# A change to a kernel

A Trainium2 kernel in raw Bass. Each change is traced through the code before it is run; then its result is given, and at the end why.

## The inputs

From the reference program:

~~~python
D_MODEL = 1024
BATCH = 1
SEQ = 128
DEPTH = 2
DEC_BATCH = 1
DEC_SEQ = 512
PAST_LEN = 128
GRID_W = 64
HEAD_DIM = 64
MLA_HEADS = 6
MLA_Q_LORA = 256
MLA_KV_LORA = 128
MLA_NOPE = 64
MLA_ROPE = 32
MLA_V = 64
NA_HEADS = 4
NA_WIN_ROWS = 8
NA_WIN_COLS = 16
GQA_HEADS = 6
GQA_KV_HEADS = 2
MIX_W = MLA_HEADS * MLA_V + NA_HEADS * HEAD_DIM + GQA_HEADS * HEAD_DIM
D_FF = -(-8 * D_MODEL // (3 * 256)) * 256
ROPE_THETA = 10000.0
Q_BLOCK = 128
EPS = 1e-6
NEG_INF = -1e30
OFF_CKV = MLA_Q_LORA
OFF_KROPE = OFF_CKV + MLA_KV_LORA
OFF_NA = OFF_KROPE + MLA_ROPE
OFF_GQA = OFF_NA + 3 * NA_HEADS * HEAD_DIM
OFF_GK = OFF_GQA + GQA_HEADS * HEAD_DIM
OFF_GV = OFF_GK + GQA_KV_HEADS * HEAD_DIM
IN_COLS = OFF_GV + GQA_KV_HEADS * HEAD_DIM
kernel_name = 'hybrid_mla_natten_gqa_diffusion_step'
~~~

The reference program's inputs, by name, type and shape:

~~~text
x_prompt: float32 [1, 128, 1024]
x_sample: float32 [1, 512, 1024]
cache_mla_ckv: float32 [1, 2, 128, 128]
cache_mla_krope: float32 [1, 2, 128, 32]
cache_na_k: float32 [1, 2, 128, 4, 64]
cache_na_v: float32 [1, 2, 128, 4, 64]
cache_gqa_k: float32 [1, 2, 128, 2, 64]
cache_gqa_v: float32 [1, 2, 128, 2, 64]
c: float32 [1, 1024]
c_ctx: float32 [1024]
w_ada: float32 [2, 1024, 6144]
b_ada: float32 [2, 6144]
norm_mix_g: float32 [2, 1024]
norm_ffn_g: float32 [2, 1024]
w_in: float32 [2, 1024, 1824]
mla_q_norm_g: float32 [2, 256]
mla_kv_norm_g: float32 [2, 128]
w_q_up: float32 [2, 256, 576]
w_kv_up: float32 [2, 128, 768]
na_rpb: float32 [2, 4, 15, 31]
gqa_q_norm_g: float32 [2, 64]
gqa_k_norm_g: float32 [2, 64]
w_out: float32 [2, 1024, 1024]
w_gate: float32 [2, 1024, 2816]
w_up: float32 [2, 1024, 2816]
w_down: float32 [2, 2816, 1024]
final_norm_g: float32 [1024]
~~~

## The kernel

This version passes the check below. Parts that the changes do not touch are left out, as marked.

~~~python
from contextlib import ExitStack
import concourse.bass as bass
from concourse import mybir
F32 = mybir.dt.float32
F32R = mybir.dt.float32r
ALU = mybir.AluOpType
ACT = mybir.ActivationFunctionType
AX = mybir.AxisListType
P = 128
DM = 1024
KD = DM // P
LAT, CTX, T = 512, 128, 640
HALF = T // 2
NT = T // P
DEPTH = 2
EPS = 1e-6
GRID_W, ROWS = 64, 8
OFF_CKV, OFF_KR, OFF_G = 256, 384, 416
G_K = OFF_G + 384
G_V = OFF_G + 512
OFF_NA = G_V + 128
# ... lines 22 to 28 left out
NADA = 48
ADA1 = 16
RING1, RING2 = 8, 3
BY_PE = 10
FIRST = list(range(BY_PE, ADA1))
GATE = list(range(40, NADA))
REST = list(range(ADA1, GATE[0]))
REST_AT = [0, 0, 5, 10, 15, 20, 24]
NEXT = list(range(ADA1)) + GATE
THREE = (3, 5, 7, 10)
AHEAD = [NEXT[2 * b - 2 + sum(t < b for t in THREE):2 * b + sum(t <= b for t in THREE)] if b else [] for b in range(FB)]
ORDER = [list(range(BY_PE, NADA)), NEXT + REST]
# ... lines 41 to 86 left out
def schedule():
# ... lines 88 to 119 left out
    for t in range(NT):
        extra[2 * (25 + 2 * t)].append(("G1", t))
        extra[2 * (26 + 2 * t)].append(("G2", t))
    for t in range(4):
        for j in range(4):
            extra[2 * (28 + 4 * t + j)].append(("GR", t, j))
# ... lines 126 to 138 left out
            order.append(("TP", k // 10 - 1))
        order += extra[2 * n]
        if 0 <= k < len(trans):
            order.append(trans[k])
        if prompt:
            order.append(("OF", k // 10 - 1))
        order += extra[2 * n + 1]
    order += [("OL", NP - 1), ("OP", NP - 1)]
    return order
SCHED = schedule()
HEAD0 = [("M",) + s for s in prep_steps(0)]
MISC = [s[1:] for s in HEAD0 + SCHED if s[0] == "M"]
MISC_AT = {s: n for n, s in enumerate(MISC)}
NM = len(MISC)
# ... lines 153 to 159 stand in the diff
    return {"Qa": 4, "Qb": 5}.get(what, 7) if g == 0 else 7
def latent_bank(e):
    return {0: 1, 1: 3, 2: 6, 3: 1}[e]
def query_bank(n):
    return 1 + 2 * (n % 2)
def kind_of_pair(pair):
    return HEADS[2 * pair][0]
def v_at(pair):
    return pair if pair < 2 else pair - 3
def last_t_of(g):
    return T_AT[("T", g, 4)]
def build(nc, a, out):
    ctx = ExitStack()
    with ctx:
        def sem(name):
            return ctx.enter_context(nc.semaphore(name))
        def sb(name, shape, dt=F32, scope=ctx):
            return scope.enter_context(nc.sbuf_tensor(name, shape, dt))
        x = sb("x", [P, KD, T])
        s0 = ExitStack()
        pT3 = sb("pT3", [P, 2, 512], F32R, s0)
        still = sb("still", [P, 512], F32R, s0)
        s0.close()
        ada_w = sb("ada_w", [P, 2, DM])
        mod = sb("mod", [P, DEPTH, NADA, 2])
        coef = sb("coef", [P, 2, KD, 2])
        s16 = ExitStack()
        junk_f = sb("junk_f", [P, 2 * T], mybir.dt.bfloat16, s16)
        s16.close()
        rstd = sb("rstd", [P, T])
# ... lines 190 to 193 left out
        b_ada = sb("b_ada", [P, DEPTH, NADA])
        norm_g = sb("norm_g", [P, DEPTH, 2, KD])
        fin_g = sb("fin_g", [P, KD])
        qn_g = sb("qn_g", [P, DEPTH, 2])
        s15 = ExitStack()
        silu_f = sb("silu_f", [P, 2, DM], F32, s15)
        s15.close()
# ... lines 201 to 208 left out
        rope = sb("rope", [P, 4, 2, 96])
# ... lines 210 to 216 left out
        s1 = ExitStack()
# ... lines 218 to 223 left out
        s1.close()
        s7 = ExitStack()
        ada_n = sb("ada_n", [P, BY_PE // 2, KD, 2 * P], F32, s7)
        s7.close()
        s12 = ExitStack()
        hT_f = sb("hT_f", [P, KD, 2, T], F32, s12)
        s12.close()
        hT = sb("hT", [P, KD, 2, T], F32R)
        s13 = ExitStack()
        hS1 = sb("hS1", [P, 4, 4, HALF], F32R, s13)
        hS2 = sb("hS2", [P, 4, 4, HALF], F32R, s13)
        act2 = sb("act2", [P, 2, 2, T], F32R, s13)
        wlo = sb("wlo", [P, 14, 512], F32R, s13)
        whi = sb("whi", [P, 14, 512], F32R, s13)
        dlo = sb("dlo", [P, 2, DM], F32R, s13)
        dhi = sb("dhi", [P, 2, DM], F32R, s13)
        s13.close()
        s14 = ExitStack()
        hS1_f = sb("hS1_f", [P, 4, 4, HALF], F32, s14)
        h_all = sb("h_all", [P, 4, 4, HALF], F32, s14)
        sb("pad_act2", [P, 2, 2, T], F32, s14)
        wraw = sb("wraw", [P, 14, 512], F32, s14)
# ... lines 246 to 251 stand in the diff
        sq = sb("sq", [P, 2, T], F32, s2)
        ada_w1 = sb("ada_w1", [P, RING1 - RING2, DM], F32, s2)
        sb("pad_z", [P, NT * IN_COLS - 6 * T - (RING1 - RING2) * DM], F32, s2)
        silu_c = sb("silu_c", [P, 2, DM], F32, s2)
        s2.close()
        s9 = ExitStack()
        sb("pad_s", [P, 4 * T], F32, s9)
        sq4 = sb("sq4", [P, 4, T], F32, s9)
        s9.close()
        s3 = ExitStack()
        sb("pad_a", [P, 6 * T], F32, s3)
        wo_raw = sb("wo_raw", [P, 2, KD, P], F32, s3)
        wo = sb("wo", [P, 2, 2, KD, P], F32R, s3)
        s3.close()
# ... lines 266 to 268 left out
        s4 = ExitStack()
# ... lines 270 to 273 left out
        ada_wq = sb("ada_wq", [P, RING2 - 2, DM], F32, s4)
        s4.close()
# ... lines 276 to 292 left out
        cond_in = sem("cond_in")
# ... lines 294 to 302 left out
        ada_done = sem("ada_done")
# ... lines 304 to 338 left out
        g_norm = sem("g_norm")
        g_roped = sem("g_roped")
# ... lines 341 to 360 left out
        pT_hi = sem("pT_hi")
        pT_ready = sem("pT_ready")
# ... lines 363 to 398 left out
        dots = sem("dots")
# ... lines 400 to 411 left out
            v = V[:, pair % 2, q, t0:t0 + n, :]
            return bass.AP(tensor=v.tensor, offset=v.offset, ap=[list(v.ap[0]), [192, n], [128, 2], [1, 64]])
        def v_sources(g, q):
            kind, h = HEADS[g]
            pair = g // 2
            res = []
            for slot in range(2):
                c0 = NA_V + 64 * (h + slot) if kind == "na" else G_V + 64 * ((h + slot) // 3)
                cc = 64 * (h + slot) if kind == "na" else 64 * ((h + slot) // 3)
                cache = vc_na if kind == "na" else vc_g
                d0 = 128 * slot
                res.append((V[:, pair % 2, q, 0:NT, d0:d0 + 64], z[:, 0:NT, c0:c0 + 64], V[:, pair % 2, 0, 0:NT, d0:d0 + 64]))
                res.append((V[:, pair % 2, q, 5, d0:d0 + 64], cache[:, cc:cc + 64], V[:, pair % 2, 0, 5, d0:d0 + 64]))
            return res
# ... lines 426 to 450 stand in the diff
            return ([u - lag] if u >= lag else []) + (list(range(UNITS - lag, UNITS)) if u == UNITS - 1 else [])
        def reciprocals(ve, l, u):
            for w in in_flight(u, 2):
                ve.wait_ge(exp_done, l * UNITS + w + 1)
                ve.reciprocal(rinv[:, w:w + 1], rsum[:, w:w + 1]).then_inc(rinv_ready, 1)
        def window(eng, l, h):
            v = a["rpb"][l, h, :]
            src = bass.AP(tensor=v.tensor, offset=v.offset, ap=[[15, 16], [1, 8], [1, WIN]])
            eng.dma_start(win[:, 0:WIN], src).then_inc(win_in if h else win_first, 16)
        def norm_unit(po, l, u):
            g, i = u // 5, u % 5
            kind = HEADS[g][0]
            if i == 4:
                t = probs_p[:, g % 4, :]
# ... lines 465 to 480 left out
        def first_piece(hf_):
            return rstd[:, hf_ * HALF:(hf_ + 1) * HALF]
# ... lines 483 to 486 left out
        def _(sp):
            def quarters(l, m, b, after):
                src = a["gate_q" if m == 0 else "up_q"][l, b]
# ... lines 490 to 493 left out
                sp.dma_start(wraw[:, s + A11:s + S2 + 1], src[0].unsqueeze(1).broadcast_to([P, 3, 512])).then_inc(quarter_in[m], 16)
                if after is not None:
                    sp.wait_ge(product_ps[m], after + 6)
                sp.dma_start(wraw[:, s + S1:s + A22 + 1], src[3].unsqueeze(1).broadcast_to([P, 2, 512])).then_inc(quarter_in[m], 16)
# ... lines 498 to 500 left out
            def ada_load(l, t):
                dst, arrived, _, _ = ada_slot(l, t)
                before = slot_users(l, t)
                if before:
                    m, u = before[-1]
                    sp.wait_ge(dots, 2 * dot_at(m, u) + 2)
                sp.dma_start(dst, a["w_adaT"][l, t * P:(t + 1) * P, :]).then_inc(arrived, 16)
# ... lines 508 to 512 left out
            for l in range(DEPTH):
                if l == 0:
# ... lines 515 to 521 left out
                    sp.dma_start(silu_c[:], a["cond"].unsqueeze(0).broadcast_to([P, 2, DM])).then_inc(cond_in, 16)
                    ada_load(0, FIRST[0])
                    ada_load(0, FIRST[1])
                    x_load(0)
                    ada_n_load(1)
                    ada_load(0, FIRST[2])
                    x_load(1)
                    ada_load(0, FIRST[3])
                    ada_n_load(2)
                    ada_load(0, FIRST[4])
# ... lines 532 to 534 left out
                    ada_load(0, FIRST[5])
# ... lines 536 to 542 left out
                if l:
                    sp.wait_ge(y_ps, l * XD)
                    sp.wait_ge(silu_done, 2)
                    sp.dma_start(silu_c[:], silu_f[:]).then_inc(cond_in, 16)
                    sp.wait_ge(dots, 2 * dot_at(l, NEXT[-1]) + 2)
                    sp.wait_ge(cond_in, 48)
# ... lines 549 to 557 left out
                for c in range(1, IC):
# ... lines 559 to 562 left out
                    for t in REST[REST_AT[c]:REST_AT[c + 1]]:
                        ada_load(l, t)
                sp.wait_ge(wq_ready, l + 1)
                sp.wait_ge(dots, 2 * dot_at(l, REST[-1]) + 2)
                sp.dma_start(wkv_raw[:], a["w_kv_up"][l]).then_inc(wkv_in, 16)
                tile = NT - 1
                sp.wait_ge(z_done, l * IC * NT + IC * NT)
                window(sp, l, 0)
                for name, c0, w in (("o_kr", OFF_KR, 32), ("o_nak", NA_K, 256), ("o_nav", NA_V, 256), ("o_gv", G_V, P)):
                    sp.dma_start(out[name][l], z[:, tile, c0:c0 + w]).then_inc(kv_out, 16)
                sp.wait_ge(c_norm, l * NT + NT)
                sp.dma_start(out["o_ckv"][l], z[:, tile, OFF_CKV:OFF_KR]).then_inc(norm_out, 16)
                for s in SCHED:
                    if s == ("G2", NT - 1):
                        sp.wait_ge(g_norm, l * NT + NT)
                        sp.dma_start(out["o_gk"][l], z[:, tile, G_K:G_V]).then_inc(norm_out, 16)
                sp.wait_ge(misc_done, l * NM + NM)
# ... lines 580 to 585 stand in the diff
                    sp.dma_start(wo_raw[:, o % 2], a["w_out"][l, :, o * P:(o + 1) * P]
# ... lines 587 to 606 stand in the diff
                        ada_load(l + 1, t)
                ahead(1, False)
                sp.wait_ge(gu_ps, l * 8 + 8)
                quarters(l, 1, 1, None)
                for b in range(1, FB):
                    n = l * QB + b - 1
                    sp.wait_ge(y_ps, l * XD + KD + KD * b)
                    down_load(l, b)
                    ahead(b, True)
                    if b + 1 < FB:
                        quarters(l, 0, b + 1, 7 * n)
                        quarters(l, 1, b + 1, 7 * n)
                        ahead(b + 1, False)
            for k in range(KD):
# ... lines 621 to 623 left out
            sp.wait_ge(kv_out, DEPTH * 64)
            sp.wait_ge(norm_out, DEPTH * 32)
        @block.tensor
        def _(pe):
# ... lines 628 to 637 left out
            def spread_rstd(n):
                pe.wait_ge(rstd5_ready, n + 1)
                for t in range(NT):
                    m = pe.matmul(ps[:, 6 + t // 4, (t % 4) * P:(t % 4 + 1) * P], rstd5[:, t:t + 1].broadcast_to([P, P]), ident[:],
# ... lines 642 to 646 left out
            def end_norm(n):
                pe.wait_ge(acc_pool, n // 2 * (POOLED - 1))
                pe.wait_ge(x_done, n // 2 * XD - 2)
                token_sums(n, rstd, True, False)
# ... lines 651 to 656 left out
                if n < 2 * DEPTH:
# ... lines 658 to 662 left out
            prev7 = [None]
            def take7(l):
                done, per_layer, n = prev7[0]
                pe.wait_ge(done, l * per_layer + n)
            def misc_step(l, what, g):
# ... lines 668 to 677 left out
                if what in ("Qa", "Qb"):
                    if kind == "mla" and g == 4:
                        pe.wait_ge(q_roped, 8 * l + 8)
                    if kind == "gqa" and what == "Qa" and h == 0:
                        pe.wait_ge(g_roped, l * 4 + 4)
                        settled(pe, passed_pe)
                if what == "Qa" or (what == "Ka" and kind != "mla") or what in ("Qb", "QKb"):
                    ts_ = range(4) if what in ("Qa", "Ka") else [4]
                    for t in ts_:
                        o0 = (t % 4) * P
                        if kind == "mla":
                            m = pe.transpose(ps[0:96, 7, o0:o0 + P], qm[:, t, h * 96:(h + 1) * 96], ident[:])
                            if what == "QKb" and h < 2:
                                m = pe.transpose(ps[0:96, 7, P:2 * P], z[:, t, OFF_KR - 64:OFF_G], ident[:])
                        else:
                            qc = (NA_Q if kind == "na" else OFF_G) + 64 * h
                            kc = NA_K + 64 * h if kind == "na" else G_K + 64 * (h // 3)
                            c0 = kc if what == "Ka" else qc
                            if kind == "gqa" and what == "Ka" and h == 0 and t == 0:
                                pe.wait_ge(g_roped, l * 4 + 4)
                                pe.wait_ge(g_norm, l * NT + NT)
# ... lines 699 to 710 left out
                elif what == "Kpe":
                    for t in range(4):
                        m = pe.transpose(ps[0:96, bank, t * P:(t + 1) * P], z[:, t, OFF_KR - 64:OFF_G], ident[:])
                else:
                    tiles = [0, 1, 2, 3] if what == "Va" else [4, 5]
                    for n, t in enumerate(tiles):
# ... lines 717 to 721 left out
                if bank == 7:
                    prev7[0] = (misc_done, NM, MISC_AT[(what, g)] + 1)
# ... lines 724 to 758 left out
            for l in range(DEPTH):
                if l == 0:
# ... lines 761 to 764 left out
                    token_sums(0, rstd, True, True).then_inc(ss_done, 1)
# ... lines 766 to 773 left out
                for c in range(IC):
                    pe.wait_ge(wi_ready, l * IC + c + 1)
                    if c == 0:
                        for k in range(KD):
                            pe.wait_ge(h_ready, l * 2 * KD + k + 1)
                            for t in range(NT):
                                m = split_mm(ps[:, t, 0:ICW], hT[:, k, 0, t * P:(t + 1) * P], hT[:, k, 1, t * P:(t + 1) * P],
                                             wi[:, 0, 0, k, :], wi[:, 0, 1, k, :], k == 0, k == KD - 1)
                                if k == KD - 1:
                                    m.then_inc(z_ps, 1)
                        continue
                    for t in range(NT):
                        n = c * NT + t
                        if n >= 6:
                            pe.wait_ge(z_done, l * IC * NT + n - 5)
                        for k in range(KD):
                            m = split_mm(ps[:, n % 6, 0:ICW], hT[:, k, 0, t * P:(t + 1) * P], hT[:, k, 1, t * P:(t + 1) * P],
# ... lines 791 to 797 stand in the diff
                for e in range(3):
                    latents(l, e)
                pe.wait_ge(still_set, l + 1)
                keep_busy(2, 6)
                pending = []
                def flush(keep):
                    while len(pending) > keep:
                        pending.pop(0)()
                for s in SCHED:
                    if s[0] == "S":
                        _, g, i = s
                        kind = HEADS[g][0]
                        u, gb, kb = S_AT[s], g % 2, key_slot(g)[0]
                        if g == 4 and i == 0:
# ... lines 812 to 844 left out
                    elif s[0] == "T":
# ... lines 846 to 865 left out
                        def pv(g=g, mt=mt, n=n, a0=a0, a1=a1):
                            pair, slot = g // 2, g % 2
                            if slot == 0 and mt == 0:
# ... lines 869 to 879 left out
                            lh, ll = (V[:, pair % 2, q, vt, 64 * slot:64 * slot + P] for q in range(2))
                            m = split_mm(ps[:, 6, c0:c1], lh, ll, pT_at(n, 0, c0, c1), pT_at(n, 1, c0, c1),
                                         slot == 0 and mt == 0, False)
                            m.then_inc(pv_done, 1)
                        pending.append(pv)
                    elif s[0] == "TP":
# ... lines 886 to 889 left out
                        for slot in range(2):
                            m = pe.transpose(ps[:, 4 + n % 2, slot * P:(slot + 1) * P], probs_p[:, (2 * pair + slot) % 4, :], ident[:])
                        m.then_inc(pT_ps, 1)
                        flush(1)
                        def pvp(pair=pair, n=n):
                            pe.wait_ge(pT_ready, l * TS + n + 1)
                            take7(l)
                            for slot in range(2):
                                lh, ll = (V[:, pair % 2, q, 4, 64 * slot:64 * slot + P] for q in range(2))
                                c0, c1 = slot * P, (slot + 1) * P
                                m = split_mm(ps[:, 7, 0:P], lh, ll, pT_at(n, 0, c0, c1), pT_at(n, 1, c0, c1),
                                             slot == 0, slot == 1)
                            m.then_inc(pv_done, 1)
                            prev7[0] = (o_ready, 2 * NP, 2 * pair + 2)
# ... lines 904 to 935 left out
                token_sums(n, rstd, True, False)
# ... lines 937 to 971 left out
                def products(m, n):
                    for i, (bank, slot, name, start) in enumerate(PRODUCTS):
# ... lines 974 to 984 left out
                        for k in range(4):
                            cols = slice(k * P, (k + 1) * P)
                            i_ = split_mm(ps[:, 4 * m + bank, 0:HALF], whi[:, 7 * m + slot, cols], wlo[:, 7 * m + slot, cols],
# ... lines 988 to 1055 left out
        def _(sc):
# ... lines 1057 to 1072 left out
            def rms(n):
                sc.wait_ge(ss_done, n + 1)
                sums = ps[:, NORM_BANK[n], 0:2 * NT].rearrange("p (t a) -> p t a", a=2)[:, :, 0]
                sc.activation(rms5[:], sums, ACT.Sqrt, scale=1.0 / DM, bias=eps[:]).then_inc(rms_ready, 1)
# ... lines 1077 to 1174 left out
            for l in range(DEPTH):
                if l == 0:
# ... lines 1177 to 1181 left out
                    sc.wait_ge(cond_in, 16)
# ... lines 1183 to 1202 left out
                    for dst, src in ((rope, a["rope"]), (mask, a["mask"])):
# ... lines 1204 to 1208 left out
                def g_square(t, squares):
                    if t:
                        sc.wait_ge(gstat, l * NT + t)
                    sc.activation(squares, z[:, t, OFF_G:G_V], ACT.Square).then_inc(gsq, 1)
# ... lines 1213 to 1217 left out
                for c in range(IC):
# ... lines 1219 to 1232 left out
                    if c == 3:
                        sc.wait_ge(z_done, l * IC * NT + 2 * NT)
                        for t in range(NT):
                            sc.activation(rstd[:, 0:256], z[:, t, 0:256], ACT.Square, accum_out=stat[:, t, 0:1]).then_inc(act_own, 1)
                            sc.wait_ge(act_own, l * 2 * NT + 2 * t + 1)
                            i = sc.activation(rstd[:, 0:P], z[:, t, OFF_CKV:OFF_KR], ACT.Square, accum_out=stat[:, t, 1:2])
# ... lines 1239 to 1241 left out
                        for t in range(NT):
                            g_square(t, rstd[:, 0:512])
# ... lines 1244 to 1301 left out
                for o in range(1, KD):
# ... lines 1303 to 1307 left out
                    if o == 1 and l + 1 < DEPTH:
                        sc.wait_ge(cond_in, 32)
                        sc.activation(silu_f[:], silu_f[:], ACT.Silu).then_inc(silu_done, 1)
# ... lines 1311 to 1400 left out
                if l + 1 < DEPTH:
# ... lines 1402 to 1407 left out
        def _(ve):
# ... lines 1409 to 1412 left out
            def ada(l, t):
                w, arrived, count, n = ada_slot(l, t)
                ve.wait_ge(arrived, count)
                for q in range(2):
                    own = 2 * n + q
                    if l == 0 or t in REST:
                        banks = ps[:, 6:8, :] if t in REST else ps[:, 0:2, :]
                        junk, after, c = banks.rearrange("p a b -> p (a b)"), own, silu_c if t < GATE[0] else silu_f
                    else:
                        junk, after, c = junk_f[:, 0:DM], own, silu_f
                    if after:
                        ve.wait_ge(dots, after)
                    i = ve.scalar_tensor_tensor(out=junk, in0=w, scalar=1.0, in1=c[:, q], op0=ALU.mult,
                                                op1=ALU.mult, accum_out=mod[:, l, t, q:q + 1])
                    i.then_inc(dots, 1)
            def ada_bias(l, t0, t1):
                ve.wait_ge(dots, 2 * dot_at(l, t1 - 1) + 2)
                ve.tensor_tensor(mod[:, l, t0:t1, :], mod[:, l, t0:t1, :],
                                 b_ada[:, l, t0:t1].unsqueeze(2).broadcast_to([P, t1 - t0, 2]), ALU.add).then_inc(ada_done, 1)
            def coefs(l, nrm):
                t0 = 24 * nrm + 8
                ve.wait_ge(ada_done, 2 * l + nrm + 1)
                ve.scalar_tensor_tensor(out=coef[:, nrm], in0=mod[:, l, t0:t0 + KD, :], scalar=1.0,
                                        in1=norm_g[:, l, nrm, :].unsqueeze(2).broadcast_to([P, KD, 2]),
                                        op0=ALU.add, op1=ALU.mult).then_inc(coef_done, 1)
            def add_square(l, k):
                ve.wait_ge(sq_ready, (2 * l + 1) * KD + k + 1)
                if k == 1:
                    ve.tensor_tensor(rstd[:], sq[:, 0], sq[:, 1], ALU.add).then_inc(acc_dve, 1)
                elif k >= 2:
                    ve.wait_ge(acc_dve, l * (KD - 2) + k - 1)
                    ve.tensor_tensor(rstd[:], rstd[:], sq[:, k % 2], ALU.add).then_inc(acc_dve, 1)
# ... lines 1445 to 1548 left out
            for l in range(DEPTH):
                if l == 0:
                    ve.wait_ge(silu_done, 1)
                    for n, t in enumerate(FIRST):
                        if n == 5:
                            inverse(2 * l)
                            wi_split(l, 0)
                        ada(l, t)
                        for k in {2: (1, 2, 3), 3: (4, 5, 6, 7)}.get(n, ()):
                            ve.wait_ge(sq_ready, k + 1)
                            if k == 1:
                                ve.tensor_tensor(rstd[:], sq[:, 0], sq[:, 1], ALU.add).then_inc(acc_first, 1)
                            else:
                                ve.wait_ge(acc_first, k - 1)
                                ve.tensor_tensor(rstd[:], rstd[:], sq[:, k % 2], ALU.add).then_inc(acc_first, 1)
                else:
                    inverse(2 * l)
                def g_sum(t, squares):
                    ve.wait_ge(gsq, l * NT + t + 1)
                    ve.tensor_reduce(stat[:, t, 2:10], squares.rearrange("p (h d) -> p h d", h=8), AX.X, ALU.add).then_inc(gstat, 1)
# ... lines 1569 to 1577 stand in the diff
                        ve.wait_ge(cstat_rms, 2 * l + 2)
                        ve.reciprocal(stat[:, :, 2:10], stat[:, :, 2:10]).then_inc(cstat, 1)
                        ve.wait_ge(cstat, 2 * l + 2)
                    ve.tensor_tensor(zg, zg, stat[:, t, 2:10].unsqueeze(2).broadcast_to([P, 8, 64]), ALU.mult).then_inc(dve_own, 1)
                def g_gain(t):
                    ve.wait_ge(dve_own, l * NT + t + 1)
                    ve.tensor_tensor(z[:, t, OFF_G:G_V], z[:, t, OFF_G:G_V], g8[:], ALU.mult).then_inc(g_norm, 1)
                if l == 0:
                    ve.wait_ge(const_in, 16 * 5)
                    ve.wait_ge(ada_n_ps, BY_PE // 2)
                    ve.tensor_tensor(mod[:, 0, 0:BY_PE, :], ps[:, 3, 0:2 * BY_PE].rearrange("p (t q) -> p t q", q=2),
                                     b_ada[:, 0, 0:BY_PE].unsqueeze(2).broadcast_to([P, BY_PE, 2]), ALU.add)
                    ada_bias(l, BY_PE, ADA1)
                    coefs(l, 0)
                modulated(l, 0)
                for c in range(1, IC):
                    wi_split(l, c)
                    if c == IC - 1:
# ... lines 1596 to 1598 left out
                        for t in range(NT):
                            g_sum(t, rstd[:, 0:512])
                        g_mean()
                    if l and c == 2:
                        ve.wait_ge(cond_in, 48)
                    for t in REST[REST_AT[c]:REST_AT[c + 1]]:
                        ada(l, t)
                    if c == 4:
                        ve.wait_ge(wqk_hi, 3 * l + 1)
                        lo(wq[:, :, 1, :], wq_raw[:], wq[:, :, 0, :]).then_inc(wq_ready, 1)
                ve.wait_ge(cstat_rms, 2 * l + 1)
                ve.reciprocal(stat[:, :, 0:2], stat[:, :, 0:2]).then_inc(cstat, 1)
                ve.wait_ge(cstat, 2 * l + 1)
                ve.wait_ge(small_in, (l + 1) * 160)
                for t in range(NT):
# ... lines 1614 to 1624 stand in the diff
                cached_keys(l, 0)
                for what, g in MISC[:3]:
                    misc_lo_part(l, what, g)
                for s in SCHED:
                    if s[0] == "S":
                        _, g, i = s
                        kind = HEADS[g][0]
                        u = S_AT[s]
                        bk = 2 * (u % 2)
                        ve.wait_ge(s_ready, l * UNITS + u + 1)
                        if kind == "na" and i < 4:
                            w = (NA_M[i][1] - NA_M[i][0] + 2) * P
                            ve.wait_ge(bias_ready, l * 16 + 4 * g + i + 1)
                            ve.tensor_tensor_reduce(out=ps[:, bk, 0:w], in0=ps[:, bk, 0:w],
                                                    in1=bias_h[:, g % 2, UNIT_OFF[i]:UNIT_OFF[i] + w], scale=-1.0, scalar=HUGE,
                                                    op0=ALU.add, op1=ALU.min, accum_out=negmax[:, u:u + 1]).then_inc(max_ready, 1)
                        else:
                            src = ps[:, bk, 0:P] if i == 4 else ps[:, bk:bk + 2, 0:HALF]
# ... lines 1643 to 1648 stand in the diff
                            c0, c1 = 0, 2 * P
                        else:
                            a0, a1 = na_range(s[2]) if HEADS[s[1]][0] == "na" else (0, 3)
                            c0, c1 = a0 * P, (a1 + 1) * P
                        ve.wait_ge(pT_hi, l * TS + n + 1)
                        lo(pT_at(n, 1, c0, c1), ps[:, 4 + n % 2, c0:c1], pT_at(n, 0, c0, c1)).then_inc(pT_ready, 1)
                    elif s[0] in ("OL", "OP"):
                        o = PAIR_TILE[s[1]]
                        part, bank, c0, c1 = (0, 6, 0, LAT) if s[0] == "OL" else (1, 7, LAT, T)
                        ve.wait_ge(o_hi, l * 2 * NP + 2 * s[1] + part + 1)
                        lo(hT[:, o, 1, c0:c1], ps[:, bank, 0:c1 - c0], hT[:, o, 0, c0:c1]).then_inc(o_ready, 1)
                    elif s[0] == "CL" or s[0] == "CT":
                        latents_lo(l, s[1])
                    elif s[0] == "C":
                        cached_keys(l, s[1])
                    elif s[0] == "M":
                        misc_lo_part(l, *s[1:])
                    elif s[0] == "WO":
                        wo_split(0)
                    elif s[0] == "WK":
                        ve.wait_ge(wqk_hi, 3 * l + 3)
                        lo(wkv[:, 1], wkv_raw[:], wkv[:, 0])
                        lo(ckvT[:, 1, LAT:640], kc_mla[:], ckvT[:, 0, LAT:640]).then_inc(wkv_ready, 1)
                    elif s[0] == "V":
                        g = s[1]
                        ve.wait_ge(v_hi, l * NV + v_at(g // 2) + 1)
# ... lines 1675 to 1683 stand in the diff
                    if o == 1 and l == 0:
                        ve.wait_ge(silu_done, 2)
                        ada(l, GATE[0])
                    if o >= 1:
                        residual(l, l * XD + o, o - 1, 2 + 2 * ((o - 1) % 3), 2)
                    if o >= 4:
                        add_square(l, o - 3)
                    if o >= 1 and l == 0:
                        ada(l, GATE[o])
                def first_lo(e):
                    ve.wait_ge(first_hi, 3 * l + e + 1)
                    g = (slice(7, 11), slice(11, 14), slice(S4, S4 + 1))[e]
                    lo(wlo[:, g], wraw[:, g], whi[:, g]).then_inc(first_ready, 1)
                first_lo(0)
                ve.wait_ge(dots, 2 * dot_at(l, NADA - 1) + 2)
                ve.tensor_tensor(mod[:, l, GATE[0]:NADA, :], mod[:, l, GATE[0]:NADA, :],
                                 b_ada[:, l, GATE[0]:NADA].unsqueeze(2).broadcast_to([P, KD, 2]), ALU.add)
# ... lines 1701 to 1813 left out
                def ahead(b, i):
                    if l + 1 < DEPTH:
# ... lines 1816 to 1854 left out
                if l + 1 < DEPTH:
                    ada_bias(l + 1, 0, ADA1)
                    coefs(l + 1, 0)
                    wi_split(l + 1, 0)
            inverse(2 * DEPTH)
            ve.wait_ge(rstd_ready, 2 * DEPTH + 1)
# ... lines 1861 to 1864 left out
        def _(po):
            def rotate_step(j, own, n, d, view, cos, sin, tmp):
                w = d // 4
                halves = view.rearrange("p h (a b w) -> p h a b w", a=2, b=2)
                s4 = sin.rearrange("p (a b w) -> p a b w", a=2, b=2)
                t4 = tmp.rearrange("p h (a b w) -> p h a b w", a=2, b=2)
                if j < 2:
                    return po.tensor_tensor(t4[:, :, :, j, :], halves[:, :, :, 1 - j, :],
                                            s4[:, :, j, :].unsqueeze(1).broadcast_to([P, n, 2, w]), ALU.mult).then_inc(pool_own, 1)
                if j == 2:
                    po.wait_ge(pool_own, own + 2)
                    return po.tensor_tensor(view, view, cos.unsqueeze(1).broadcast_to([P, n, d]), ALU.mult).then_inc(pool_own, 1)
                po.wait_ge(pool_own, own + 3)
                return po.tensor_tensor(view, view, tmp, ALU.add)
            def rotate(*turn):
                for j in range(4):
                    i = rotate_step(j, *turn)
                return i
            OWN = 3 * 12
            po.memset(ones[:], 1.0).then_inc(ones_set, 1)
            po.memset(eps[:], EPS).then_inc(ones_set, 1)
            def add_squares(l):
                for k in range(1, POOLED):
                    po.wait_ge(sq_ready, (2 * l + 2) * KD + k + 1)
                    if k == 1:
                        po.tensor_tensor(rstd[:], sq4[:, 0], sq4[:, 1], ALU.add).then_inc(acc_pool, 1)
                    else:
                        po.wait_ge(acc_pool, l * (POOLED - 1) + k - 1)
                        po.tensor_tensor(rstd[:], rstd[:], sq4[:, k % 4], ALU.add).then_inc(acc_pool, 1)
# ... lines 1894 to 1907 stand in the diff
                              0.0).then_inc(vz_done, 1)
                po.wait_ge(z_done, l * IC * NT + 2 * NT)
                for t in range(4):
                    if t:
                        po.wait_ge(q_roped, l * 8 + t)
                    rotate(l * OWN + 3 * t, 1, 32, z[:, t, OFF_KR:OFF_G].unsqueeze(1), rope[:, t, 0, 64:96], rope[:, t, 1, 64:96],
                           rstd[:, LAT:LAT + 32].unsqueeze(1)).then_inc(q_roped, 1)
                po.wait_ge(wi_ready, l * IC + IC)
                settled(po, passed_po)
# ... lines 1917 to 1925 stand in the diff
                po.memset(bass.AP(tensor=z0.tensor, offset=z0.offset, ap=[list(z0.ap[0]), [BIAS_COLS, 2],
                                                                          [ZERO_OFF[1] - ZERO_OFF[0], 2], [1, P]]), 0.0)
                value_zeros(0)
                for s in SCHED:
                    if s[0] == "BM":
                        h = s[1]
                        if h:
                            po.wait_ge(win_in, 16 * (3 * l + h))
                        else:
                            po.wait_ge(win_first, 16 * l + 16)
                        if h >= 2:
                            po.wait_ge(max_ready, l * UNITS + 5 * (h - 1))
                        for n in range(4):
                            m0, m1 = NA_M[n]
                            cols = (m1 - m0 + 1) * 16
                            kc0 = 16 * (m0 - n) + 16
                            w = win[:]
                            src = bass.AP(tensor=w.tensor, offset=w.offset + WIN - 1 - 15 * kc0,
                                          ap=[list(w.ap[0]), [-15, cols], [-1, ROWS]])
                            c0, b0 = NA_OFF[n], BIAS_OFF[n]
                            po.tensor_tensor(bias_h[:, h % 2, b0:b0 + cols * ROWS].rearrange("p (c r) -> p c r", r=ROWS), src,
                                             mask[:, c0 // ROWS:c0 // ROWS + cols].unsqueeze(2).broadcast_to([P, cols, ROWS]),
                                             ALU.add).then_inc(bias_ready, 1)
                        if h + 1 < 4:
                            po.wait_ge(bias_ready, l * 16 + 4 * h + 4)
                            window(po, l, h + 1)
                    elif s[0] == "QR":
                        t = s[1]
                        po.wait_ge(qm_done, l * 2 * NT + 2 * t + 2)
# ... lines 1955 to 1961 stand in the diff
                            norm_unit(po, l, u)
# ... lines 1963 to 1969 stand in the diff
                            if t:
                                po.wait_ge(g_roped, l * 4 + t)
                        i = rotate_step(j, *g_turn(t, ztmp[:]))
                        if j == 3:
                            i.then_inc(g_roped, 1)
                def sums(m, b):
                    n = l * QB + b - 1
                    src = a["gate_q" if m == 0 else "up_q"][l, b]
                    po.wait_ge(quarter_in[m], 48 * n + 48)
                    po.dma_start(wraw[:, 7 * m + S3:7 * m + S1 + 1], src[2].unsqueeze(1).broadcast_to([P, 3, 512]),
                                 accum_op=ALU.add).then_inc(sum_in[m], 16)
                    po.wait_ge(sum_in[m], 32 * n + 16)
                    po.dma_start(wraw[:, 7 * m + S2], src[3], accum_op=ALU.add).then_inc(sum_in[m], 16)
                    po.wait_ge(sum_in[m], 32 * n + 32)
# ... lines 1984 to 1992 left out
def constants():
# ... lines 1994 to 2004 left out
    rope = np.stack([np.concatenate([cg, cm], 1), np.concatenate([sg, sm], 1)], 1).reshape(4, P, 2, 96)
    rope = np.ascontiguousarray(rope.transpose(1, 0, 2, 3)).astype(np.float32)
    parts = []
    for n in range(4):
# ... lines 2009 to 2012 left out
        parts.append(np.where((k >= start) & (k < start + 16), 0.0, -1e30))
    mask = np.concatenate(parts, 1).astype(np.float32)
    return rope, mask, np.eye(P, dtype=np.float32)
def kernel(**inputs):
# ... lines 2017 to 2020 left out
    rope, mask, ident = constants()
    xs = g["x_sample"][0].reshape(ROWS, GRID_W, DM).transpose(1, 0, 2).reshape(LAT, DM)
    rpb = np.pad(g["na_rpb"].transpose(0, 1, 3, 2), ((0, 0), (0, 0), (16, 16), (0, 0)))
    rpb = rpb.reshape(DEPTH, 4, 63 * 15)[:, :, ::-1]
    w_in = np.concatenate([g["w_in"][:, :, :416], g["w_in"][:, :, 1184:], g["w_in"][:, :, 416:1184]], 2)
    feat = lambda v: v.reshape(*v.shape[:-1], -1, P)
    def quarters(w):
        w = w.reshape(DEPTH, 2, 4, P, FB, 2, P).transpose(0, 4, 5, 1, 3, 2, 6)
        return w.reshape(DEPTH, FB, 4, P, 4 * P)
    arrays = {
        "gate_q": quarters(g["w_gate"]), "up_q": quarters(g["w_up"]),
        "x": np.concatenate([xs, g["x_prompt"][0]], 0).T,
        "cond": np.stack([g["c"][0], g["c_ctx"]]),
# ... lines 2034 to 2041 left out
        "rope": rope, "mask": mask, "ident": ident,
# ... lines 2043 to 2046 left out
        "na_v": g["cache_na_v"][0].reshape(DEPTH, P, 256),
        "g_v": g["cache_gqa_v"][0].reshape(DEPTH, P, P),
# ... lines 2049 to 2052 left out
    outs = {"o_y": (DM, T), "o_ckv": (DEPTH, P, P), "o_kr": (DEPTH, P, 32), "o_nak": (DEPTH, P, 256),
            "o_nav": (DEPTH, P, 256), "o_gk": (DEPTH, P, P), "o_gv": (DEPTH, P, P)}
# ... lines 2055 to 2061 left out
    ys = y[:LAT].reshape(GRID_W, ROWS, DM).transpose(1, 0, 2).reshape(1, LAT, DM)
    return (np.ascontiguousarray(y[LAT:])[None], np.ascontiguousarray(ys),
            r["out_o_ckv"][None], r["out_o_kr"][None], r["out_o_nak"].reshape(1, DEPTH, P, 4, 64),
            r["out_o_nav"].reshape(1, DEPTH, P, 4, 64), r["out_o_gk"].reshape(1, DEPTH, P, 2, 64),
            r["out_o_gv"].reshape(1, DEPTH, P, 2, 64))
~~~

## The check

Each version is built for the chip and then run in the instruction-level simulator with its race detector on. The run must end, and the outputs must be finite and agree with the reference within bounds. A version can fail by a data race, a semaphore race, a deadlock, NaN or inf, wrong values, a read of memory that it has not written, or a refusal by the build. The simulator fills memory that was never written with NaN and refuses most reads of bytes that still belong to an earlier tile.

## Change 1, to the kernel above

~~~diff
--- before.py
+++ after.py
@@ -153,7 +153,7 @@
 T_AT = {s: n for n, s in enumerate([s for s in SCHED if s[0] in ("T", "TP")])}
 S_AT = {s: n for n, s in enumerate([s for s in SCHED if s[0] == "S"])}
 NV = 5
-LATE_G = 3
+BIAS_AT = 12
 def misc_bank(what, g):
     if g == 4:
         return 3 if what in ("Ka", "Kpe") else 7
@@ -246,6 +246,9 @@
         sb("pad_whi", [P, 14, 512], F32, s14)
         draw = sb("draw", [P, 2, DM], F32, s14)
         s14.close()
+        s17 = ExitStack()
+        ada_g = sb("ada_g", [P, 2, DM], F32, s17)
+        s17.close()
         s2 = ExitStack()
         tn = sb("tn", [P, 2, T], F32, s2)
         hf = sb("hf", [P, 2, T], F32, s2)
@@ -426,25 +429,28 @@
         def ring_of(l, t):
             if l and t not in REST:
                 return 2, NEXT.index(t)
-            if t >= GATE[0]:
-                return 2, t - GATE[0]
             return (RING2, t - ADA1) if t in REST else (RING1, t - BY_PE)
         def ada_slot(l, t):
-            ring, n = ring_of(l, t)
-            slot = n % ring
-            if slot < 2:
+            slot = slot_of(l, t)
+            if l == 0 and t >= GATE[0] and slot >= 6:
+                where = ada_g[:, slot - 6]
+            elif slot < 2:
                 where = ada_w[:, slot]
             elif slot < RING2:
                 where = ada_wq[:, slot - 2]
             else:
                 where = ada_w1[:, slot - RING2]
             return where, ada_in[slot], 16 * (len(slot_users(l, t)) + 1), dot_at(l, t)
+        def slot_of(l, t):
+            if l == 0 and t >= GATE[0]:
+                return (6, 7, 0, 1)[(t - GATE[0]) % 4]
+            ring, n = ring_of(l, t)
+            return n % ring
         def dot_at(l, t):
             return l * len(ORDER[0]) + ORDER[l].index(t)
         def slot_users(l, t):
-            slot = ring_of(l, t)[1] % ring_of(l, t)[0]
             tiles = [(m, u) for m in range(l + 1) for u in ORDER[m]][:dot_at(l, t)]
-            return [(m, u) for m, u in tiles if ring_of(m, u)[1] % ring_of(m, u)[0] == slot]
+            return [(m, u) for m, u in tiles if slot_of(m, u) == slot_of(l, t)]
         def pT_at(n, q, c0, c1):
             return pT3[:, q, c0:c1] if n % 3 == 2 else pT[:, n % 3, q, c0:c1]
         def in_flight(u, lag):
@@ -580,6 +586,11 @@
                 sp.wait_ge(v_ready, l * NV + NV)
                 sp.wait_ge(kv_out, l * 64 + 64)
                 sp.wait_ge(norm_out, l * 32 + 32)
+                if l + 1 < DEPTH:
+                    sp.dma_start(silu_f[:], a["cond"].unsqueeze(0).broadcast_to([P, 2, DM])).then_inc(cond_in, 16)
+                    for t in GATE[:2]:
+                        ada_load(l, t)
+                gate, up = a["gate_q"][l, 0], a["up_q"][l, 0]
                 for o in range(KD):
                     if o >= 2:
                         sp.wait_ge(wo_ready, l * KD + o - 1)
@@ -587,20 +598,17 @@
                                  .rearrange("(k p) n -> p k n", p=P)).then_inc(wo_in[o % 2], 16)
                     if o == 1:
                         sp.wait_ge(o_ready, l * 2 * NP + 2 * NP)
-                        if l + 1 < DEPTH:
-                            sp.dma_start(silu_f[:], a["cond"].unsqueeze(0).broadcast_to([P, 2, DM])).then_inc(cond_in, 16)
-                            for t in GATE[:2]:
-                                ada_load(l, t)
+                    for t in (GATE[2:4] if o == 1 else GATE[o + 2:o + 3]) if o and l + 1 < DEPTH else []:
+                        ada_load(l, t)
                     if o == 3:
-                        gate, up = a["gate_q"][l, 0], a["up_q"][l, 0]
                         sp.dma_start(wraw[:, 7:11], gate.rearrange("q p n -> p q n")).then_inc(first_in[0], 16)
+                    elif o == 4:
                         sp.dma_start(wraw[:, 11:14], up[0:3].rearrange("q p n -> p q n")).then_inc(first_in[1], 16)
                         sp.dma_start(wraw[:, S4], up[3]).then_inc(first_in[2], 16)
+                    elif o == 5:
                         quarters(l, 0, 1, None)
+                    elif o == 6:
                         down_load(l, 0)
-                    if l == 0 and o >= 3:
-                        for t in GATE[2:4] if o == 3 else GATE[o:o + 1]:
-                            ada_load(l, t)
                 def ahead(b, third):
                     tiles = AHEAD[b] if l + 1 < DEPTH else []
                     for t in tiles[2:] if third else tiles[:2]:
@@ -791,7 +799,7 @@
                                          wi[:, c % 2, 0, k, :], wi[:, c % 2, 1, k, :], k == 0, k == KD - 1)
                         m.then_inc(z_ps, 1)
                 pe.wait_ge(z_done, l * IC * NT + IC * NT)
-                prev7[0] = (ada_done, 2, 2)
+                prev7[0] = (dots, 0, 2 * dot_at(l, REST[-1]) + 2)
                 for what, g in MISC[:3]:
                     misc_step(l, what, g)
                 pe.wait_ge(c_norm, l * NT + NT)
@@ -1569,9 +1577,6 @@
                 def g_mean():
                     ve.wait_ge(gstat, l * NT + NT)
                     ve.tensor_scalar(stat[:, :, 2:10], stat[:, :, 2:10], 1.0 / 64, EPS, ALU.mult, ALU.add).then_inc(cstat_ms, 1)
-                def g_scale(t):
-                    g_divide(t)
-                    g_gain(t)
                 def g_divide(t):
                     zg = z[:, t, OFF_G:G_V].rearrange("p (h d) -> p h d", h=8)
                     if t == 0:
@@ -1614,11 +1619,6 @@
                     ve.tensor_scalar(z[:, t, 0:256], z[:, t, 0:256], stat[:, t, 0:1], None, ALU.mult)
                     ve.scalar_tensor_tensor(out=z[:, t, OFF_CKV:OFF_KR], in0=z[:, t, OFF_CKV:OFF_KR],
                                             scalar=stat[:, t, 1:2], in1=kv_g[:], op0=ALU.mult, op1=ALU.mult).then_inc(c_norm, 1)
-                if l:
-                    for t in range(NT):
-                        g_scale(t)
-                ada_bias(l, ADA1, GATE[0])
-                coefs(l, 1)
                 def wo_split(o):
                     ve.wait_ge(wo_hi, l * KD + o + 1)
                     lo(wo[:, o % 2, 1], wo_raw[:, o % 2], wo[:, o % 2, 0]).then_inc(wo_ready, 1)
@@ -1643,6 +1643,9 @@
                             ve.tensor_reduce(negmax[:, u:u + 1], src, AX.XY if len(src.shape) == 3 else AX.X, ALU.max,
                                              negate=True).then_inc(max_ready, 1)
                         reciprocals(ve, l, u)
+                        if u == BIAS_AT:
+                            ada_bias(l, ADA1, GATE[0])
+                            coefs(l, 1)
                     elif s[0] in ("T", "TP"):
                         n = T_AT[s]
                         if s[0] == "TP":
@@ -1675,9 +1678,9 @@
                         for dst, src, hi in v_sources(g, 1):
                             i = lo(dst, src, hi)
                         i.then_inc(v_ready, 1)
-                    elif s[0] == "G1" and l == 0:
+                    elif s[0] == "G1":
                         g_divide(s[1])
-                    elif s[0] == "G2" and l == 0:
+                    elif s[0] == "G2":
                         g_gain(s[1])
                 for o in range(1, KD):
                     wo_split(o)
@@ -1894,14 +1897,8 @@
             po.wait_ge(table_in, 32)
             for l in range(DEPTH):
                 def g_turn(t, turn):
-                    return (l * OWN + (24 if l == 0 or t >= LATE_G else 12) + 3 * t, 8, 64, z[:, t, OFF_G:G_V].rearrange("p (h d) -> p h d", h=8),
+                    return (l * OWN + 24 + 3 * t, 8, 64, z[:, t, OFF_G:G_V].rearrange("p (h d) -> p h d", h=8),
                             rope[:, t, 0, 0:64], rope[:, t, 1, 0:64], turn.rearrange("p (h d) -> p h d", h=8))
-                def g_rotate(t, turn):
-                    po.wait_ge(g_norm, l * NT + t + 1)
-                    if t:
-                        po.wait_ge(g_roped, l * 4 + t)
-                    rotate(*g_turn(t, turn)).then_inc(g_roped, 1)
-                    po.wait_ge(g_roped, l * 4 + t + 1)
                 def value_zeros(half):
                     zeros = V[:, half, 0, 0, 64:P].bitcast(F32)
                     po.memset(bass.AP(tensor=zeros.tensor, offset=zeros.offset, ap=[list(zeros.ap[0]), [192, 12], [1, 64]]),
@@ -1917,9 +1914,6 @@
                 po.memset(K[:, :, 1, :].bitcast(F32), 0.0).then_inc(key_zeros, 1)
                 po.wait_ge(dots, 2 * dot_at(l, REST[-1]) + 2)
                 po.memset(still[:].bitcast(F32), 0.0).then_inc(still_set, 1)
-                if l:
-                    for t in range(LATE_G):
-                        g_rotate(t, rstd[:, 0:512])
                 po.wait_ge(z_done, l * IC * NT + IC * NT)
                 settled(po, passed_po)
                 z0 = bias_h[:, 0, ZERO_OFF[0]:ZERO_OFF[0] + P]
@@ -1955,7 +1949,7 @@
                         po.wait_ge(q_roped, l * 8 + 4 + t)
                         view = qm[:, t, :].rearrange("p (h d) -> p h d", h=6)[:, :, 64:96]
                         tmp = rstd[:, 0:192].rearrange("p (h d) -> p h d", h=6)
-                        rotate(l * OWN + 12 + (3 * LATE_G if l else 0) + 3 * t, 6, 32, view, rope[:, t, 0, 64:96], rope[:, t, 1, 64:96],
+                        rotate(l * OWN + 12 + 3 * t, 6, 32, view, rope[:, t, 0, 64:96], rope[:, t, 1, 64:96],
                                tmp).then_inc(q_roped, 1)
                     elif s[0] == "S":
                         for u in in_flight(S_AT[s], 2):
@@ -1963,7 +1957,7 @@
                     elif s[0] == "QU" and s[1] == 9:
                         po.wait_ge(qm_ps, l * 2 * NT + 2 * NT)
                         value_zeros(1)
-                    elif s[0] == "GR" and s[1] >= (0 if l == 0 else LATE_G):
+                    elif s[0] == "GR":
                         _, t, j = s
                         if j == 0:
                             po.wait_ge(g_norm, l * NT + t + 1)
~~~

### Trace

1. The hunks, in order.
- a. `LATE_G` goes, `BIAS_AT = 12` comes.
- b. New SBUF tensor `ada_g` [P, 2, DM] F32 in scope `s17`, closed at once.
- c. `ring_of`, `ada_slot`, `slot_of`, `slot_users`: layer 0 GATE tiles take slots 6, 7, 0, 1; slots 6 and 7 lie in `ada_g`; semaphores `ada_in`, `dots`.
- d. SP: the `silu_f` load (`cond_in`) and GATE[:2] move ahead of the `o` loop; the other GATE loads and the `wraw` loads are spread over `o`.
- e. PE: `prev7` starts from `dots`, not `ada_done` (bank 7).
- f. DVE: `g_scale` and the early `ada_bias`/`coefs(l, 1)` go; the latter return at `u == 12`; G1 and G2 run in both layers (`z`, `stat`, `g_norm`, `mod`, `coef`).
- g. Pool: `g_rotate` goes, GR runs in both layers, `pool_own` offsets change.

2. Slots and counts. In layer 0, FIRST = 10..15 takes slots 0..5, REST = 16..39 takes (t−16) % 3. GATE 40..47 takes 6, 7, 0, 1, 6, 7, 0, 1. RING1 = 8, so slots 6 and 7 lie inside the ring; neither had a user. `ada_load` and `ada` both go through `ada_slot`, so counts agree: tile 40 waits `ada_in[6]` ≥ 16, tile 44 ≥ 32. Tile 44's load waits `dots` ≥ 2·30+2 = 62, both dots of tile 40. Tile 42 follows REST tile 37 in slot 0. Layer 1 counts shrink on both sides alike. No count disagrees.

3. GATE loads against the DVE loop. SP loads 40, 41 first, then 42, 43 at o=1, GATE[4] at o=2, GATE[5] at 3, GATE[6] at 4, GATE[7] at 5; `GATE[8:9]` and `GATE[9:10]` are empty. DVE runs per o: `wo_split(o)`, `ada(l, GATE[o])`, with GATE[0] also at o=1. Can SP block on a dot that needs a later SP load? At SP o=2 the `wo_raw` load is issued, then tile 44 waits for tile 40, done at DVE o=1. At o=3 tile 45 waits for 41 (DVE o=1). At o=4 tile 46 waits for 42 (DVE o=2), at o=5 tile 47 waits for 43 (DVE o=3). Each needs only SP loads already issued, so no cycle forms.

4. Where `ada_g` lies. `s7`, `s12` close before `hT`; `s13`, `s14`, `s17`, `s2`, `s9`, `s3` all start right after `hT`. `ada_g` takes floats 0..2047 of that region. In `s3`, `pad_a` is 6·640 = 3840 floats, so `wo_raw` begins beyond it. `wraw` starts after 5120+5120+2560 floats, also clear. The bytes are those of `tn`, `hf`, part of `sq`, of `z` (the `pad_z` sum makes this region NT·IN_COLS), and of `hS1`. The loads come after `misc_done` ≥ l·NM+NM, `v_ready` ≥ l·NV+NV, `kv_out` and `norm_out`, which cover the transposes, the V copies and the output DMAs that read `z`. Pool's rotations on `z` end before PE's `g_roped` ≥ l·4+4 wait within a misc step. The scores of the "na" and "gqa" units read transposed copies. The `z` side closes.

5. `ada_g` against the second norm. `add_square(l, o − 3)` runs at DVE o=4..7 and reads `sq[:, 0]`, `sq[:, 1]`. `sq` in `s2` lies at floats 2560..3839, after `tn` (0..1279) and `hf` (1280..2559). `ada_g` ends at 2047, so `sq` is untouched. `tn` and `hf` overlap it; their users (`modulated`, possibly `residual`) are left out. The last reads of `ada_g` are tiles 44 and 45 at DVE o=4, 5, and `ve.wait_ge(dots, 2 * dot_at(l, NADA - 1) + 2)` follows the loop.

6. The `silu_f` load. It formerly stood behind `sp.wait_ge(o_ready, l * 2 * NP + 2 * NP)`; now it stands before that wait. `s15` is closed at once, so `silu_f` (2048 floats) shares bytes with what lines 201 onward allocate: `rope` (768 floats) is printed among them, the rest is left out. ACT loads `rope` and `mask` in layer 0, and layer 1 reads `rope` again, while the passing code writes `silu_f` between; so the layout of those lines is not the simple overlap, or other tensors fill the first 2048 floats. That `s15` exists at all shows an alias with something dead by then. The old place tied two things to `o_ready`: GATE[:2] into `ada_w`, and `silu_f`. `ada_w` follows the closed `s0` (`pT3` 1024 floats, `still` 512), so it overlaps `pT3`, which the PV matmuls read until the end of attention. That explains the wait for `ada_w`. Tiles 42 and 43 into `ada_w` still come after `o_ready` at o=1, since the wait precedes the `for t` line. For `silu_f` the aliased tensors are not printed; the new position is covered by `misc_done`, `v_ready` and the output DMAs only.

7. The reader of `silu_f`. ACT waits `cond_in` ≥ 32 at o=1, then Silu; DVE waits `silu_done` ≥ 2. The order of `cond_in` increments stays 16, 32, 48, and the first was long consumed through the chain to `misc_done`. Unchanged values hold.

8. Bank 7. REST dots write junk to `ps[:, 6:8, :]`. `take7(l)` waits `dots` ≥ l·0 + 2·dot_at(l, 39)+2: layer 0 gives 2·29+2 = 60; layer 1 gives dot_at = 38+47 = 85, so 172. `dot_at` uses 38 as the layer 0 length, which is right. The dots are chained by `after = own`, so this covers both banks. Keeping `ada_done` would have deadlocked; it is replaced.

9. The moved `ada_bias`, `coefs`. `ada_done` still counts 2 per layer, and `coefs` waits 2l+2 right after. `coef[:, 1]` and `mod` 16..31 are read from the residual onwards, after attention; DVE's reads of these `mod` columns follow that wait. `coef_done` waits elsewhere are left out but keep their counts. The neighbour `reciprocals` writes `rinv`, disjoint. The GATE junk `ps[:, 0:2, :]` is timed as before.

10. G1, G2, GR in layer 1. `g_divide(0)` waits `cstat_rms` ≥ 4 and `cstat` ≥ 4; the earlier `cstat` 3 precedes it on DVE. `g_gain` waits `dve_own` ≥ 5+t+1. SP waits `g_norm` ≥ 10 before `o_gk`. Pool's `pool_own`: kr turns 0..11, QR 12+3t, GR 24+3t, total 36 = OWN, the order layer 0 used with `3 * LATE_G if l else 0`. This needs QR before GR in SCHED, which the old layer 1 offset of 24+9 for t=3 also required. The removed `g_rotate` waits on `g_norm` and `g_roped` recur in GR at j=0, and its temp `rstd` gives way to `ztmp`. PE waits `g_roped` ≥ 8 and `g_norm` ≥ 10 before gqa transposes.

11. The `wraw` loads only move later, to o=3..5. SP at o=4..6 waits `wo_ready` alone; `first_lo` comes after the DVE loop. `gate, up` are DRAM views. `down_load(l, 0)`, formerly at o=3, is now at o=6; its lines are left out.

12. Weighing. No printed line yields a cycle, a count mismatch or an unordered access. The riskiest new access is the `silu_f` DMA ahead of `o_ready`, with the `ada_g` loads beside it; the lines that guard them are `sp.wait_ge(misc_done, l * NM + NM)` and the `v_ready`, `kv_out`, `norm_out` waits. If the unseen alias of `silu_f` is live in late attention, a data race would come first. On the printed code the forecast is a pass.

Verdict before the run: it passes the check (chance of passing: 62 in 100).

### Result

The version passed the check. It also gave the right result on a Trainium2 chip.

## Why change 1 passed

A near version failed with a data race:

~~~text
RaceCondition: Single-core race (core 0)
WRITE(ada_w) without proper synchronization with prior op READ(pT3) which is DVE instruction #487, but this WRITE is only synchronized with DVE instructions through #484. The current op is SDMA packets on HWDGE queue of SP (qSPDynamicHW) engines 0,1,2,3,4,5,6,7,8,9,10,11,12,13,14,15 (#65 on engine 0).
Prior Instruction I-11269 : DVE TensorTensor wait:S[pT_hi]>=75 out=[dt.float32r@pT3_set+512:[[1024, 128], [1, 512]]] in=[dt.float32@ps_set+2048:[[4096, 128], [1, 512]], dt.float32@pT3_set:[[1024, 128], [1, 512]]] op=AluOpType.subtract  update:S[pT_ready]++1
[cut]
~~~

From that version to this one (the hunks that bear on the fault; one other is left out):

~~~diff
--- before.py
+++ after.py
@@ -247,4 +247,7 @@
         draw = sb("draw", [P, 2, DM], F32, s14)
         s14.close()
+        s17 = ExitStack()
+        ada_g = sb("ada_g", [P, 2, DM], F32, s17)
+        s17.close()
         s2 = ExitStack()
         tn = sb("tn", [P, 2, T], F32, s2)
@@ -427,11 +430,10 @@
             if l and t not in REST:
                 return 2, NEXT.index(t)
-            if t >= GATE[0]:
-                return 2, t - GATE[0]
             return (RING2, t - ADA1) if t in REST else (RING1, t - BY_PE)
         def ada_slot(l, t):
-            ring, n = ring_of(l, t)
-            slot = n % ring
-            if slot < 2:
+            slot = slot_of(l, t)
+            if l == 0 and t >= GATE[0] and slot >= 6:
+                where = ada_g[:, slot - 6]
+            elif slot < 2:
                 where = ada_w[:, slot]
             elif slot < RING2:
@@ -440,10 +442,14 @@
                 where = ada_w1[:, slot - RING2]
             return where, ada_in[slot], 16 * (len(slot_users(l, t)) + 1), dot_at(l, t)
+        def slot_of(l, t):
+            if l == 0 and t >= GATE[0]:
+                return (6, 7, 0, 1)[(t - GATE[0]) % 4]
+            ring, n = ring_of(l, t)
+            return n % ring
         def dot_at(l, t):
             return l * len(ORDER[0]) + ORDER[l].index(t)
         def slot_users(l, t):
-            slot = ring_of(l, t)[1] % ring_of(l, t)[0]
             tiles = [(m, u) for m in range(l + 1) for u in ORDER[m]][:dot_at(l, t)]
-            return [(m, u) for m, u in tiles if ring_of(m, u)[1] % ring_of(m, u)[0] == slot]
+            return [(m, u) for m, u in tiles if slot_of(m, u) == slot_of(l, t)]
         def pT_at(n, q, c0, c1):
             return pT3[:, q, c0:c1] if n % 3 == 2 else pT[:, n % 3, q, c0:c1]
@@ -591,8 +597,9 @@
                     sp.dma_start(wo_raw[:, o % 2], a["w_out"][l, :, o * P:(o + 1) * P]
                                  .rearrange("(k p) n -> p k n", p=P)).then_inc(wo_in[o % 2], 16)
-                    if o >= 2 and l + 1 < DEPTH:
-                        ada_load(l, GATE[o])
+                    if o == 1:
+                        sp.wait_ge(o_ready, l * 2 * NP + 2 * NP)
+                    for t in (GATE[2:4] if o == 1 else GATE[o + 2:o + 3]) if o and l + 1 < DEPTH else []:
+                        ada_load(l, t)
                     if o == 3:
-                        sp.wait_ge(o_ready, l * 2 * NP + 2 * NP)
                         sp.dma_start(wraw[:, 7:11], gate.rearrange("q p n -> p q n")).then_inc(first_in[0], 16)
                     elif o == 4:
~~~

`ada_w` is allocated right after `s0.close()`, so `ada_w[:, 0]` lies on the 1024 floats of `pT3`. A DMA into reused bytes has to wait for the last engine instruction that reads those bytes of the old tensor. The Trainium skill, "DMA: Bandwidth & Descriptors", states that DMA engines do not wait on semaphores; only a wait on the issuing sequencer holds them back.

The near version sent `GATE[:2]` to slots 0 and 1, in `ada_w`, with the `o_ready` wait coming only at `o == 3`. Its message names a write of `ada_w` against the DVE `lo(pT_at(n, 1, c0, c1), ...)`. In layer 0, `pT_hi>=75` gives n = 74; 74 % 3 = 2 selects `pT3`, and `ps_set+2048` is bank 4. The writer is likely tile 40, in slot 0.

Here `slot_of` returns `(6, 7, 0, 1)`, so tiles 40 and 41 land in `ada_g`. The first GATE writes to `ada_w`, tiles 42 and 43, follow `sp.wait_ge(o_ready, l * 2 * NP + 2 * NP)` at `o == 1`. The last `o_ready` increments come from OL and OP, the final entries of `SCHED`. The kernel before the change had that same wait ahead of `GATE[:2]`. The loads into `ada_g` stand behind the `misc_done`, `v_ready`, `kv_out` and `norm_out` waits.

The trace in hindsight. Step 6 decided it: it found `ada_w` over `pT3` and the `o_ready` wait ahead of tiles 42 and 43. Step 12 ranked `silu_f` riskiest; the near version failed on `ada_w` instead.

Step 4 is false in "part of `sq`": `ada_g` covers floats 0..2047 and `sq` starts at 2560, as step 5 then states. Step 11 is false in "waits `wo_ready` alone": in layer 0, `ada_load` of tiles 46 and 47 also waits on `dots` at `o == 4` and `o == 5`, as step 3 states. The counts 62, 60, 172 and 36 hold.

Steps 4 (place of `z`), 5 (users of `tn`, `hf`), 6 (alias of `silu_f`), 10 (QR before GR) and 11 (`down_load`) rested on left-out lines. The simulator pass settles them for the checker only; the chip run gave the right result. The deadlock claimed in step 8 is not run.

To carry over. When a DMA load is moved ahead of a semaphore wait, find which closed-scope tensor shares the destination's bytes and check that a wait on its last reader still precedes the load on the issuing queue, or that the load goes to other bytes.
